# A change to a kernel

A Trainium2 kernel in Tile for eight cores. Each change is traced through the code before it is run; then its result is given, and at the end why.

## The inputs

From the reference program:

~~~python
D_MODEL = 1024
BATCH = 1
SEQ = 256
DEPTH = 2
EPS = 1e-6
HEAD_DIM = 64
ATT_HEADS = 4
ATT_WIDTH = ATT_HEADS * HEAD_DIM
DILATED_PATTERNS = ((128, 1), (512, 4), (2048, 16))
ATT_BLOCK = 128
REL_BUCKETS = 32
REL_MAX_DISTANCE = 2048
GLA_HEADS = 4
GLA_DK = 64
GLA_DV = 128
GLA_RANK = 16
GLA_TAU = 16.0
GLA_CHUNK = 64
CONV_CH = 256
CONV_WIDTH = 3
MIX_WIDTH = ATT_WIDTH + GLA_HEADS * GLA_DV + CONV_CH
SPLIT_SIZES = (ATT_WIDTH, ATT_WIDTH, ATT_WIDTH,
               GLA_HEADS * GLA_DK, GLA_HEADS * GLA_DK,
               GLA_HEADS * GLA_DV, GLA_HEADS * GLA_DV,
               GLA_RANK,
               CONV_CH, CONV_CH, CONV_CH)
IN_COLS = 3 * ATT_WIDTH + 2 * GLA_HEADS * GLA_DK + 2 * GLA_HEADS * GLA_DV + GLA_RANK + 3 * CONV_CH
FFN_DENSE = 2816
N_EXPERTS = 8
TOP_K = 2
FFN_EXPERT = 3584
N_DENSE = (DEPTH + 1) // 2
N_MOE = DEPTH // 2
kernel_name = "hybrid_dilated_gla_shortconv_moe"
_drawn_inputs = setup_float32
def setup_float32(seed: int = 0) -> dict:
    key = jax.random.key(0)
    ks = jax.random.split(key, 20)
    f32 = jnp.float32
    def nrm(k, shape, fan_in):
        return jax.random.normal(k, shape, f32) * fan_in ** -0.5
    def gain(k, shape):
        return 1.0 + 0.02 * jax.random.normal(k, shape, f32)
    return {
        "x": jax.random.normal(ks[0], (BATCH, SEQ, D_MODEL), f32),
        "w_mix_in": nrm(ks[1], (DEPTH, D_MODEL, IN_COLS), D_MODEL),
        "w_mix_out": nrm(ks[2], (DEPTH, MIX_WIDTH, D_MODEL), MIX_WIDTH),
        "g_mix": gain(ks[3], (DEPTH, D_MODEL)),
        "rel_bias": 0.2 * jax.random.normal(ks[4], (REL_BUCKETS, ATT_HEADS), f32),
        "gla_w_gate": nrm(ks[5], (DEPTH, GLA_RANK, GLA_HEADS * GLA_DK), GLA_RANK),
        "gla_b_gate": 0.1 * jax.random.normal(ks[6], (DEPTH, GLA_HEADS * GLA_DK), f32),
        "gla_g_norm": gain(ks[7], (DEPTH, GLA_DV)),
        "conv_w": nrm(ks[8], (DEPTH, CONV_WIDTH, CONV_CH), CONV_WIDTH),
        "g_ffn": gain(ks[9], (DEPTH, D_MODEL)),
        "ffn_w1": nrm(ks[10], (N_DENSE, D_MODEL, FFN_DENSE), D_MODEL),
        "ffn_w3": nrm(ks[11], (N_DENSE, D_MODEL, FFN_DENSE), D_MODEL),
        "ffn_w2": nrm(ks[12], (N_DENSE, FFN_DENSE, D_MODEL), FFN_DENSE),
        "moe_router": nrm(ks[13], (N_MOE, D_MODEL, N_EXPERTS), D_MODEL),
        "moe_w1": nrm(ks[14], (N_MOE, N_EXPERTS, D_MODEL, FFN_EXPERT), D_MODEL),
        "moe_w3": nrm(ks[15], (N_MOE, N_EXPERTS, D_MODEL, FFN_EXPERT), D_MODEL),
        "moe_w2": nrm(ks[16], (N_MOE, N_EXPERTS, FFN_EXPERT, D_MODEL), FFN_EXPERT),
        "g_final": gain(ks[17], (D_MODEL,)),
    }
def setup_float32(seed=0):
    import zlib
    import numpy as np
    out = dict(_drawn_inputs(seed))
    spreads = {}
    factors = {}
    for name, (base, spread) in spreads.items():
        noise = np.random.default_rng([zlib.crc32(name.encode()), seed]).standard_normal(out[name].shape)
        drawn = base * np.exp(spread * noise) if base else spread * noise
        out[name] = __import__('jax').numpy.asarray(drawn.astype(out[name].dtype))
    for name, factor in factors.items():
        out[name] = (out[name] * factor).astype(out[name].dtype)
    return out
def setup_inputs():
    return {k: jnp.asarray(v).astype(jnp.bfloat16) for k, v in setup_float32(0).items()}
~~~

## The kernel

This version passes the check below.

~~~python
import contextlib
import math
import numpy as np
import concourse.bass as bass
from concourse import mybir
F32 = mybir.dt.float32
F16 = mybir.dt.float16
BF = mybir.dt.bfloat16
ACT = mybir.ActivationFunctionType
ALU = mybir.AluOpType
AX = mybir.AxisListType
ENG = mybir.EngineType
GROUP = [list(range(8))]
EPS = 1e-6
CAP = 96
REST = 160
RING = 28
FALLBACK = False
WARM = 6
N_START = 5
N_FFN = 10
N_MIX = 18
MESH = ("core_a", "core_b", "hbm")
PAIR = ("core_a", "core_b")
def input_shard_spec():
    return {
        "w_mix_out": (None, None, MESH),
        "rel_bias": (None, PAIR),
        "gla_w_gate": (None, None, PAIR),
        "gla_b_gate": (None, PAIR),
        "conv_w": (None, None, PAIR),
        "g_ffn": (None, MESH),
        "g_final": (MESH,),
        "ffn_w1": (None, None, MESH),
        "ffn_w3": (None, None, MESH),
        "ffn_w2": (None, MESH, None),
        "moe_router": (None, MESH, None),
        "moe_w1": (None, MESH, None, None),
        "moe_w3": (None, MESH, None, None),
        "moe_w2": (None, MESH, None, None),
    }
def _bucket(d):
    max_exact = 16
    if d < max_exact:
        return d
    r = np.float32(np.log(np.float32(d) / np.float32(max_exact))) / np.float32(math.log(2048 / max_exact))
    return min(max_exact + int(np.float32(r) * np.float32(16)), 31)
def _tables():
    onehot = np.zeros((32, 384), np.float16)
    lnm = np.full((1, 384), -1e30, np.float32)
    for u in range(384):
        d = 255 - u
        if d < 0:
            continue
        m = (1 if d <= 128 else 0) + (1 if d % 4 == 0 else 0) + (1 if d % 16 == 0 else 0)
        if m:
            onehot[_bucket(d), u] = 1
            lnm[0, u] = math.log(m)
    s, t = np.arange(128)[:, None], np.arange(256)[None, :]
    half = np.concatenate([np.eye(128), s < t[:, :128], s <= t % 128], axis=1).astype(np.float16)
    flip = np.eye(128, dtype=np.float32)[::-1].copy()
    return onehot, lnm, half, flip
def kernel(tc, ins, outs):
    nc = tc.nc
    V, A, P, T, S = nc.vector, nc.scalar, nc.gpsimd, nc.tensor, nc.sync
    onehot_np, lnm_np, half_np, flip_np = _tables()
    with contextlib.ExitStack() as st:
        sb = st.enter_context(tc.sbuf_pool(name="sb", bufs=1))
        mw = st.enter_context(tc.sbuf_pool(name="mw", bufs=RING))
        ps = st.enter_context(tc.psum_pool(name="ps", bufs=8))
        st.enter_context(tc.manual_schedule(engines={ENG.PE, ENG.SP, ENG.Activation, ENG.DVE}))
        def tile(name, shape, dt=F32, bufs=1):
            return sb.tile(shape, dt, name=name, tag=name, bufs=bufs)
        def big(dt=F16):
            return sb.tile([128, 2048], dt, name="big", tag="big", bufs=4)
        def big8():
            return big().rearrange("p (r t) -> p r t", r=8)
        def tmp(n=256, p=128):
            return sb.tile([128, 258], F32, name="tmp", tag="tmp", bufs=12)[0:p, 0:n]
        def ring(k):
            return mw.tile([128, 2048], BF, name="w", tag="w").rearrange("p (k f) -> p k f", k=k)
        def bank(dt=F32):
            return ps.tile([128, 512 if dt == F32 else 1024], dt, name="bank", tag="bank", bufs=8)
        def act(out, in_, func, bias=0.0, scale=1.0):
            return A.activation(out=out, in_=in_, func=func, bias=bias, scale=scale)
        def ts(out, in0, s1, op0, s2=None, op1=None, eng=V):
            if op1 is None:
                return eng.tensor_scalar(out=out, in0=in0, scalar1=s1, scalar2=None, op0=op0)
            return eng.tensor_scalar(out=out, in0=in0, scalar1=s1, scalar2=s2, op0=op0, op1=op1)
        def tt(out, in0, in1, op, eng=V):
            return eng.tensor_tensor(out=out, in0=in0, in1=in1, op=op)
        def stt(out, in0, scalar, in1, op0, op1, eng=V):
            return eng.scalar_tensor_tensor(out=out, in0=in0, scalar=scalar, in1=in1, op0=op0, op1=op1)
        def const(name, arr, dt, q=A):
            t = tile(name, list(arr.shape), dt)
            q.dma_start(out=t[:], in_=nc.inline_tensor(arr, name="tab_" + name)[:, :])
            return t
        def xbuf(name, shape, dt=F16):
            t = tile(name, shape, dt)
            shared.append(t[:])
            return t[:]
        shared = []
        mg = hr2 = xbuf("xa", [128, 8, 256])
        hTb = hr = xbuf("xb", [128, 8, 256])
        recv = xbuf("xc", [128, 8, 256])
        yr2 = recv[0:80]
        sall = xbuf("sall", [8, 256], F32)
        la = xbuf("la", [128, 8, 18], F32)
        yr = xbuf("yr", [CAP, 8, 128])
        sa = xbuf("sa", [128, 8, 2], F32)
        cc = st.enter_context(tc.collective(replica_groups=GROUP, shared_outs=shared, sems=12))
        sems = list(cc.sems)
        A.preload_act_table_set("natural_log_exp_and_others")
        x_rows = big(BF).rearrange("p (t d) -> p t d", t=2)
        xin = ins["x"][0].rearrange("(t p) d -> p t d", p=128)
        for t in range(2):
            S.dma_start(out=x_rows[:, t, :], in_=xin[:, t, :])
        gm_b = tile("gm_b", [128, 8], BF)
        rb_b = tile("rb_b", [32, 1], BF)
        vec_b = tile("vec_b", [128, 40], BF)
        vec = tile("vec", [128, 40], F32)
        wg = tile("wg", [128, 2, 64], BF)
        with nc.allow_non_contiguous_dma(reason="small vectors"):
            A.dma_start(out=gm_b[:], in_=ins["g_mix"][0].rearrange("(k p) -> p k", p=128))
            half = const("half", half_np, F16)
            onehot = const("onehot", onehot_np, F16)
            A.dma_start(out=rb_b[:], in_=ins["rel_bias"][:, :])
            lnm = const("lnm", lnm_np, F32)
        vec2_b = tile("vec2_b", [128, 40], BF)
        vec2 = tile("vec2", [128, 40], F32)
        def small(col, n, src, p0=0, p1=128):
            vec_b_ = vec_b if 10 <= col < 20 else vec2_b
            with nc.allow_non_contiguous_dma(reason="small vectors"):
                S.dma_start(out=vec_b_[p0:p1, col : col + n], in_=src)
        ident, strict, causal = half[:, 0:128], half[:, 128:256], half[:, 256:512]
        pid = S.partition_id()
        j = S.snap(pid // 2)
        par = S.snap(pid % 2)
        offs = {}
        vpid = V.partition_id()
        vpar = V.snap(vpid % 2, min_val=0, max_val=1)
        def load_mix_in(l, gate=None, between=()):
            w = tile("wmix", [128, 8, 400], BF)
            wi = ins["w_mix_in"][l].rearrange("(k p) f -> p k f", p=128)
            for dst, even, odd, n in (
                (0, 768 + 64 * j, 64 * j, 64),
                (64, 2304, 2304, 16),
                (80, 1024 + 64 * j, 256 + 64 * j, 64),
                (144, 1792 + 128 * j, 2320 + 64 * j, 64),
                (208, 1856 + 128 * j, 2832 + 64 * j, 64),
                (272, 1280 + 128 * j, 512 + 64 * j, 64),
                (336, 1344 + 128 * j, 2576 + 64 * j, 64),
            ):
                if n == 16:
                    col = even
                else:
                    key = dst
                    if key not in offs:
                        offs[key] = nc.s_assert_within(S.snap(even * (1 - par) + odd * par), 0, 3024, skip_runtime_bounds_check_because="a column offset of w_mix_in for some core")
                    col = offs[key]
                load(w[:, :, dst : dst + n], wi[:, :, bass.ds(col, n)], gate)
                if dst in between:
                    between[dst]()
            return w
        def load_mix_out(l, gate=None):
            w = tile("wout", [128, 8, 128], BF)
            src = ins["w_mix_out"][l]
            load(w[:, 0:8:2], src[256:768, :].rearrange("(r p) d -> p r d", p=128), gate)
            load(w[0:64, 1:8:2], src[0:256, :].rearrange("(r p) d -> p r d", p=64), gate)
            load(w[64:128, 1:8:2], src[768:1024, :].rearrange("(r p) d -> p r d", p=64), gate)
            return w
        def load(dst, src, gate=None):
            d = S.dma_start(out=dst, in_=src)
            if gate is not None:
                tc.add_manual_dep(
                    d.ins, gate.ins.name,
                    mybir.DependencyInfo(mybir.DependencyClass.Sync, mybir.DependencyReason.DATA),
                    reason="paced load",
                )
        def moe_loads():
            while True:
                for g in range(14):
                    f = slice(256 * g, 256 * g + 256)
                    for name in ("moe_w1", "moe_w3"):
                        t = ring(8)
                        yield t, ins[name][0, 0][:, f].rearrange("(k p) f -> p k f", p=128)
                    t = ring(2)
                    yield t, ins["moe_w2"][0, 0][f, :].rearrange("(k p) f -> p k f", p=128)
        moe_iter = moe_loads()
        units = []
        halves = []
        def prefetch(n, gate=None):
            for _ in range(n):
                if not halves:
                    if len(units) == 42:
                        return
                    t, src = next(moe_iter)
                    units.append(t)
                    h = t.shape[1] // 2
                    halves.extend([(t[:, 0:h], src[:, 0:h]), (t[:, h:], src[:, h:])])
                load(*halves.pop(0), gate)
        V.memset(vec_b[:], 0.0)
        V.memset(vec2_b[:], 0.0)
        ones16 = tile("ones16", [128, 512], F16)
        V.memset(ones16[:], 1.0)
        eps = tile("eps", [128, 1])
        V.memset(eps[:], EPS)
        onesb = tile("onesb", [128, 128], BF)
        V.memset(onesb[:], 1.0)
        onesf = tile("onesf", [128, 128], F32)
        V.memset(onesf[:], 1.0)
        def warm(n):
            b = bank()
            for _ in range(n):
                T.matmul(b[:], lhsT=ones16[:, 0:128], rhs=ones16[:], start=True, stop=True)
        warm(8)
        identb = tile("identb", [128, 128], BF)
        V.tensor_copy(identb[:], ident)
        rb16 = tile("rb16", [32, 1], F16)
        V.tensor_copy(rb16[:], rb_b[:])
        brow = bank()
        T.matmul(brow[0:1, 0:384], lhsT=rb16[:], rhs=onehot[:], start=True, stop=True)
        brow_s = tile("brow_s", [1, 384])
        tt(brow_s[:], brow[0:1, 0:384], lnm[:], ALU.add)
        gm = tile("gm", [128, 8])
        V.tensor_copy(gm[:], gm_b[:])
        bscr = nc.dram_tensor("bias_rows", [1, 384], F32)
        bh = tmp()
        def smalls_a():
            small(10, 2, ins["gla_b_gate"].rearrange("l p -> p l"), 0, 64)
            S.dma_start(out=wg[64:80], in_=ins["gla_w_gate"].rearrange("l r c -> r l c"))
        def smalls_b():
            S.dma_start(out=bscr[:, :], in_=brow_s[:])
            small(12, 2, ins["gla_g_norm"].rearrange("l p -> p l"))
            small(14, 6, ins["conv_w"].rearrange("l w p -> p (l w)"), 64, 128)
            S.dma_start(out=flip[:], in_=nc.inline_tensor(flip_np, name="tab_flip")[:, :])
        def bias_rows():
            S.dma_start(out=bh, in_=bass.AP(bscr, 0, [[1, 128], [1, 256]]))
        flip = tile("flip", [128, 128])
        wm = [load_mix_in(0, between={80: smalls_a, 208: smalls_b, 336: bias_rows}), None]
        junk = tile("junk", [128, 1024], BF)
        ssx = tile("ssx", [128, 2])
        for t in range(2):
            A.activation(out=junk[:], in_=x_rows[:, t, :], func=ACT.Square, accum_out=ssx[:, t : t + 1])
        rx = tile("rx", [128, 2])
        act(rx[:], ssx[:], ACT.Ln, bias=eps[:], scale=1.0 / 1024)
        act(rx[:], rx[:], ACT.Exp, scale=-0.5)
        hT0 = big8()
        for k in range(8):
            tp = bank(BF)
            for t in range(2):
                T.transpose(tp[:, 128 * t : 128 * t + 128], x_rows[:, t, 128 * k : 128 * k + 128], identb[:])
            if k % 2 == 0:
                ts(hT0[:, k, :], tp[:, 0:256], gm[:, k : k + 1], ALU.mult)
            else:
                act(hT0[:, k, :], tp[:, 0:256], ACT.Copy, scale=gm[:, k : k + 1])
        xob = tile("xob", [128, 2, 128], BF)
        V.tensor_copy(xob[:], x_rows[:, :, bass.ds(128 * vpid, 128)])
        tpx = bank(BF)
        for t in range(2):
            T.transpose(tpx[:, 128 * t : 128 * t + 128], xob[:, t, :], identb[:])
        xT = tile("xT", [128, 256])
        V.tensor_copy(xT[:], tpx[:, 0:256])
        xTg = tile("xTg", [128, 256])
        dgs = [tmp(128), tmp(128)]
        for t in range(2):
            ts(dgs[t], ident, rx[:, t : t + 1], ALU.mult)
        rbc0 = tmp()
        wdiag = tile("wdiag", [128, 2, 3, 64], F16)
        wg8 = tile("wg8", [128, 2, 64], F16)
        bias = tile("bias", [128, 256])
        def rstd0():
            rb = bank()
            for t in range(2):
                T.matmul(rb[:, 128 * t : 128 * t + 128], lhsT=onesf[:], rhs=dgs[t], start=True, stop=True)
            V.tensor_copy(rbc0, rb[:, 0:256])
            V.tensor_copy(vec[:], vec_b[:])
            ts(wg8[64:80], wg[64:80], 8.0, ALU.mult)
            return rbc0
        def diag0():
            for l in range(2):
                for i in range(3):
                    c = 14 + 3 * l + i
                    ts(wdiag[64:128, l, i, :], half[64:128, 64:128], vec[64:128, c : c + 1], ALU.mult, eng=P)
        def bias0():
            diag0()
            bflip = bank()
            T.matmul(bflip[:, 0:256], lhsT=flip[:], rhs=bh, start=True, stop=True)
            act(bias[:], bflip[:, 0:256], ACT.Copy)
        wo = [load_mix_out(0), None]
        small(8, 2, ins["g_ffn"].rearrange("l p -> p l"))
        small(20, 1, ins["g_mix"][1, bass.ds(128 * pid, 128)].rearrange("(p o) -> p o", o=1))
        small(21, 1, ins["g_final"].rearrange("(p o) -> p o", o=1))
        small(24, 8, ins["moe_router"][0])
        fw = {}
        for name in ("ffn_w1", "ffn_w3"):
            for h in range(2):
                t = mw.tile([128, 2048], BF, name="w", tag="w")[:, 0:1408].rearrange("p (k f) -> p k f", k=4)
                load(t, ins[name][0, 512 * h : 512 * h + 512, :].rearrange("(k p) f -> p k f", p=128))
                fw[name, h] = t
        fw2 = [ring(2), ring(2)]
        load(fw2[0], ins["ffn_w2"][0, 0:256, :].rearrange("(k p) f -> p k f", p=128))
        load(fw2[1][0:96, 0, :], ins["ffn_w2"][0, 256:352, :])
        prefetch(N_START)
        def gather(pairs):
            got = []
            for d, src_, pat in pairs:
                sem = sems.pop(0)
                got.append((sem, cc.remote_dma_broadcast_einops(d, src_, remote_sem=sem, repeat=pat), d))
            for sem, inc, d in got:
                cc.wait_inc(sem, inc, acquire=[d])
        def alltoall(dst, src_):
            sem = sems.pop(0)
            inc = cc.remote_dma_broadcast_einops(dst, src_, remote_sem=sem, rearrange="R p S f -> S p R f")
            cc.wait_inc(sem, inc, acquire=[dst])
        def mix(l, hT, rstd, rcol, extra=None):
            w = wm[l]
            def proj(c0, m, p0=0):
                b = bank()
                for k in range(8):
                    T.matmul(b[p0 : p0 + m, 0:256], lhsT=w[:, k, c0 : c0 + m], rhs=hT[:, k, :], start=(k == 0), stop=(k == 7))
                return b
            def evac(out, src, scale=1.0):
                n = out.shape[0]
                p0 = out.start_partition()
                stt(out, src, scale, rbc[p0 : p0 + n, :], ALU.mult, ALU.mult)
            G = slice(0, 64)
            C = slice(64, 128)
            bg = vec[G, 10 + l : 11 + l]
            up = tile("up", [128, 258], F16)
            P.memset(up[C, 0:2], 0.0)
            if l:
                rbc = rstd()
            pq = proj(0, 80)
            if not l:
                rbc = rstd()
            qa = tile("qa", [80, 256], F16)
            evac(qa[:], pq[0:80, 0:256], scale=0.125)
            pk = proj(80, 64)
            zb = bank()
            T.matmul(zb[G, 0:256], lhsT=wg8[64:80, l, :], rhs=qa[64:80, :], start=True, stop=True)
            az, ez, lz, mz, cum, dd = (tmp() for _ in range(6))
            act(az[G], zb[G, 0:256], ACT.Abs, bias=bg)
            act(ez[G], az[G], ACT.Exp, scale=-1.0)
            act(lz[G], ez[G], ACT.Ln, bias=1.0)
            ka = tile("ka", [64, 256], F16)
            evac(ka[:], pk[G, 0:256])
            ts(mz[G], zb[G, 0:256], bg, ALU.add, 0.0, ALU.min)
            pc = proj(144, 128)
            sb_ = bank()
            T.matmul(sb_[:, 0:256], lhsT=qa[G, 128:256], rhs=ka[:, 0:256], start=True, stop=True)
            T.matmul(sb_[:, 256:384], lhsT=qa[G, 0:128], rhs=ka[:, 0:128], start=True, stop=True)
            c_sb = tile("c_sb", [128, 256], F32)
            evac(c_sb[:], pc[:, 0:256])
            vb = []
            for t in range(2):
                b = bank()
                for k in range(8):
                    T.matmul(
                        b[:, 0:128], lhsT=hT[:, k, 128 * t : 128 * t + 128], rhs=w[:, k, 272:400], start=(k == 0), stop=(k == 7)
                    )
                vb.append(b)
            if extra is not None:
                extra()
            pv = proj(336, 64, 64)
            warm(4)
            V.tensor_tensor_scan(out=cum[G], data0=mz[G], data1=lz[G], initial=0.0, op0=ALU.add, op1=ALU.subtract)
            e2 = tmp()
            act(e2, c_sb[:], ACT.Exp, scale=-1.0)
            act(e2, e2, ACT.Ln, bias=1.0)
            act(e2, e2, ACT.Exp, scale=-1.0)
            mid = cum[G, 63:256:128]
            tt(
                dd[G].rearrange("p (b t) -> p b t", b=2),
                cum[G].rearrange("p (b t) -> p b t", b=2),
                mid.unsqueeze(2).to_broadcast([64, 2, 128]),
                ALU.subtract,
            )
            rd = tile("rd", [128, 1])
            ts(dd[G], dd[G], -576.0, ALU.max, 576.0, ALU.min)
            tt(rd[G], cum[G, 191:192], cum[G, 63:64], ALU.subtract)
            eq, ek, kt, qt = (tmp() for _ in range(4))
            act(ek[G], dd[G], ACT.Exp, scale=-1.0 / 16)
            act(eq[G], dd[G], ACT.Exp, scale=1.0 / 16)
            act(rd[G], rd[G], ACT.Exp, scale=1.0 / 16)
            lg = tile("lg", [128, 384])
            mx = tile("mx", [128, 2])
            sm = tile("sm", [128, 2])
            pr = tile("pr", [128, 384], F16)
            parts = ((0, 0, 256), (1, 256, 128))
            for t, c, n in parts:
                V.tensor_tensor_reduce(
                    out=lg[:, c : c + n], in0=sb_[:, c : c + n], in1=bias[:, 256 - n : 256], scale=1.0, scalar=-3e38,
                    op0=ALU.add, op1=ALU.max, accum_out=mx[:, t : t + 1],
                )
            ts(mx[:], mx[:], -1.0, ALU.mult)
            cv = tmp()
            evac(cv[C], pv[C, 0:256])
            tt(up[C, 2:258], c_sb[0:64, :], c_sb[64:128, :], ALU.mult)
            tt(kt[G], ka[:], ek[G], ALU.mult)
            tt(qt[G], qa[G], eq[G], ALU.mult)
            kl = tile("kl", [128, 128])
            ts(kl[G], kt[G, 0:128], rd[G, 0:1], ALU.mult)
            for t, c, n in parts:
                A.activation(
                    out=pr[:, c : c + n], in_=lg[:, c : c + n], func=ACT.Exp, bias=mx[:, t : t + 1], accum_out=sm[:, t : t + 1]
                )
            v_sb = tile("v_sb", [128, 2, 128], F16)
            for t in range(2):
                act(v_sb[:, t, :], vb[t][:, 0:128], ACT.Copy, scale=rcol()[:, t : t + 1])
            yb = bank()
            for i in range(3):
                T.matmul(yb[C, 0:256], lhsT=wdiag[C, l, i, :], rhs=up[C, i : i + 256], start=(i == 0), stop=(i == 2))
            ab = bank()
            for o, lh, q in ((0, kt[G, 0:128], 0), (128, kt[G, 128:256], 128), (256, kl[G], 128)):
                T.matmul(ab[:, o : o + 128], lhsT=lh, rhs=qt[G, q : q + 128], start=True, stop=True)
            V.reciprocal(out=sm[:], in_=sm[:])
            for t, c, n in parts:
                ts(pr[:, c : c + n], pr[:, c : c + n], sm[:, t : t + 1], ALU.mult)
            at = tile("at", [128, 384], F16)
            tt(at[:, 0:256], ab[:, 0:256], causal, ALU.mult)
            act(at[:, 256:384], ab[:, 256:384], ACT.Copy)
            ptb = bank(F16)
            for i in range(3):
                T.transpose(ptb[:, 128 * i : 128 * i + 128], pr[:, 128 * i : 128 * i + 128], ident)
            ob = bank()
            T.matmul(ob[:, 0:128], lhsT=v_sb[:, 0, 0:128], rhs=at[:, 0:128], start=True, stop=True)
            T.matmul(ob[:, 128:256], lhsT=v_sb[:, 1, 0:128], rhs=at[:, 128:256], start=True, stop=False)
            T.matmul(ob[:, 128:256], lhsT=v_sb[:, 0, 0:128], rhs=at[:, 256:384], start=False, stop=True)
            pt = tile("pt", [128, 384], F16)
            V.tensor_copy(pt[:], ptb[:, 0:384])
            osq = tile("osq", [128, 256], BF)
            act(osq[:], ob[:, 0:256], ACT.Square)
            oa = bank()
            T.matmul(oa[G, 0:128], lhsT=v_sb[:, 0, 0:64], rhs=pt[:, 256:384], start=True, stop=True)
            T.matmul(oa[G, 128:256], lhsT=v_sb[:, 0, 0:64], rhs=pt[:, 0:128], start=True, stop=False)
            T.matmul(oa[G, 128:256], lhsT=v_sb[:, 1, 0:64], rhs=pt[:, 128:256], start=False, stop=True)
            sqb = bank()
            T.matmul(sqb[:, 0:256], lhsT=onesb[:], rhs=osq[:], start=True, stop=True)
            both = tile("both", [128, 2, 256], F16)
            tt(both[C, 1], yb[C, 0:256], cv[C, :], ALU.mult)
            if l == 0:
                V.tensor_copy(vec2[:], vec2_b[:])
                pre_g(8)
            sg, og, rg = tmp(), tmp(), tmp()
            stt(sg, c_sb[:], vec[:, 12 + l : 13 + l], e2, ALU.mult, ALU.mult)
            act(both[G, 1], oa[G, 0:256], ACT.Copy)
            tt(og, ob[:, 0:256], sg, ALU.mult)
            act(rg, sqb[:, 0:256], ACT.Ln, bias=eps[:], scale=1.0 / 128)
            act(rg, rg, ACT.Exp, scale=-0.5)
            tt(both[:, 0], og, rg, ALU.mult)
            mixed = tile("mixed", [128, 256], F16)
            ready = V.tensor_copy(mixed[:], both[:, bass.ds(vpar, 1), :].rearrange("p a t -> p (a t)"))
            warm(9)
            return mixed, ready
        def outproj(l, mixed, ready, n):
            gather([(mg, mixed[:], "R p f -> S p R f")])
            prefetch(n, ready)
            b = bank()
            for k in range(8):
                T.matmul(b[:, 0:256], lhsT=wo[l][:, k, :], rhs=mg[:, k, :], start=(k == 0), stop=(k == 7))
            return b
        def share_h(b, after):
            xg = tile("xg", [128, 256], F16)
            gcol = share_h.g
            warm(3)
            stt(xg[:], b[:, 0:256], vec2[:, gcol : gcol + 1], xTg[:], ALU.mult, ALU.add)
            tt(xT[:], xT[:], b[:, 0:256], ALU.add)
            sq = tile("sq", [128, 256], BF)
            act(sq[:], xT[:], ACT.Square)
            sb1 = bank()
            T.matmul(sb1[0:1, 0:256], lhsT=onesb[:, 0:1], rhs=sq[:], start=True, stop=True)
            srow = tile("srow", [1, 256])
            ready = V.tensor_copy(srow[:], sb1[0:1, 0:256])
            warm(5)
            hT = hTb
            gather([(hT, xg[:], "R p f -> S p R f"), (sall, srow[:], "R p f -> S (R p) f")])
            after(ready)
            rr = tile("rr", [128, 258])
            def rstd(cols=True):
                rb = bank()
                T.matmul(rb[:, 0:256], lhsT=onesf[0:8, :], rhs=sall, start=True, stop=True)
                for t in range(2 if cols else 0):
                    T.matmul(
                        rb[:, 256 + t : 257 + t], lhsT=sall[:, 128 * t : 128 * t + 128], rhs=onesf[0:8, 0:1], start=True, stop=True
                    )
                n = 258 if cols else 256
                act(rr[:, 0:n], rb[:, 0:n], ACT.Ln, bias=eps[:], scale=1.0 / 1024)
                act(rr[:, 0:n], rr[:, 0:n], ACT.Exp, scale=-0.5)
                return rr[:, 0:256]
            return hT, rstd, (lambda: rr[:, 256:258])
        def pre_g(gcol):
            ts(xTg[:], xT[:], vec2[:, gcol : gcol + 1], ALU.mult)
            share_h.g = gcol
        def combine(part, n, ready):
            warm(10)
            alltoall(recv, part)
            prefetch(n, ready)
            b = bank()
            for k in range(8):
                T.matmul(b[:, 0:256], lhsT=ident, rhs=recv[:, k, :], start=(k == 0), stop=(k == 7))
            return b
        def after_mix0(ready):
            wm[1] = load_mix_in(1, ready)
            wo[1] = load_mix_out(1, ready)
            prefetch(N_FFN, ready)
        mixed, ready = mix(0, hT0, rstd0, lambda: rx, extra=bias0)
        hT, rstd, rcol = share_h(outproj(0, mixed, ready, 3), after_mix0)
        pre_g(20)
        gT = tile("gT", [128, 3, 256], F16)
        rbc = rstd(False)
        fts = ((0, 128), (128, 128), (256, 96))
        pend = None
        for f, (f0, m) in enumerate(fts):
            b1, b3 = bank(), bank()
            for b, w in ((b1, "ffn_w1"), (b3, "ffn_w3")):
                for k in range(8):
                    T.matmul(
                        b[0:m, 0:256], lhsT=fw[w, k // 4][:, k % 4, f0 : f0 + m], rhs=hT[:, k, :], start=(k == 0), stop=(k == 7)
                    )
            a1, a3, s1 = tmp(), tmp(), tmp()
            tt(a1[0:m], b1[0:m, 0:256], rbc[0:m], ALU.mult)
            act(s1[0:m], a1[0:m], ACT.Exp, scale=-1.0)
            act(s1[0:m], s1[0:m], ACT.Ln, bias=1.0)
            act(s1[0:m], s1[0:m], ACT.Exp, scale=-1.0)
            if pend is not None:
                pend()
            tt(a3[0:m], b3[0:m, 0:256], rbc[0:m], ALU.mult)
            tt(a3[0:m], a3[0:m], a1[0:m], ALU.mult)
            def pend(m=m, f=f, s1=s1, a3=a3):
                tt(gT[0:m, f, :], s1[0:m], a3[0:m], ALU.mult)
        pend()
        part = big8()
        pbs = [bank() for _ in range(4)]
        for f0, f1 in ((0, 1), (1, 2), (2, 3)):
            for r in range(8):
                for f in range(f0, f1):
                    m = fts[f][1]
                    T.matmul(
                        pbs[r // 2][:, 256 * (r % 2) : 256 * (r % 2) + 256],
                        lhsT=fw2[f // 2][0:m, f % 2, 128 * r : 128 * r + 128],
                        rhs=gT[0:m, f, :],
                        start=(f == 0 and r % 2 == 0),
                        stop=(f == 2 and r % 2 == 1),
                    )
        for r in range(0, 8, 2):
            dst = part[:, r : r + 2, :].rearrange("p a b -> p (a b)")
            if r % 4 == 0:
                ready = V.tensor_copy(dst, pbs[r // 2][:])
            else:
                act(dst, pbs[r // 2][:], ACT.Copy)
        hT, rstd, rcol = share_h(combine(part, 3, ready), lambda ready: prefetch(N_MIX, ready))
        mixed, ready = mix(1, hT, rstd, rcol)
        pre_g(9)
        wrg = tile("wrg", [128, 8])
        ts(wrg[:], vec2[:, 24:32], vec2[:, 9:10], ALU.mult)
        iota = tile("iota", [128, 256])
        P.iota(iota[:], pattern=[[1, 256]], base=1, channel_multiplier=0, allow_small_or_imprecise_dtypes=True)
        b = outproj(1, mixed, ready, 3)
        tt(xT[:], xT[:], b[:, 0:256], ALU.add)
        xg = tile("xg", [128, 256], F16)
        stt(xg[:], b[:, 0:256], vec2[:, 9:10], xTg[:], ALU.mult, ALU.add)
        sq = tile("sq", [128, 256], BF)
        act(sq[:], xT[:], ACT.Square)
        lb = bank()
        for t in range(2):
            T.matmul(lb[:, 9 * t : 9 * t + 8], lhsT=xT[:, 128 * t : 128 * t + 128], rhs=wrg[:], start=True, stop=True)
        for t in range(2):
            T.matmul(lb[:, 9 * t + 8 : 9 * t + 9], lhsT=sq[:, 128 * t : 128 * t + 128], rhs=onesb[:, 0:1], start=True, stop=True)
        tp = bank(F16)
        for t in range(2):
            T.transpose(tp[:, 128 * t : 128 * t + 128], xg[:, 128 * t : 128 * t + 128], ident)
        lp = tile("lp", [128, 18])
        V.tensor_copy(lp[:], lb[:, 0:18])
        xr = tile("xr", [128, 256], F16)
        hr_ready = act(xr[:], tp[:, 0:256], ACT.Copy)
        warm(WARM)
        gather([(la, lp[:], "R p f -> S p R f"), (hr, xr[:], "R p f -> S p R f")])
        ls = tile("ls", [128, 2, 9])
        V.tensor_reduce(
            out=ls[:].rearrange("p a b -> p (a b)"), in_=la.rearrange("p r c -> p c r"), axis=AX.X, op=ALU.add
        )
        r0 = tile("r0", [128, 2])
        act(r0[:], ls[:, :, 8], ACT.Ln, bias=eps[:], scale=1.0 / 1024)
        act(r0[:], r0[:], ACT.Exp, scale=-0.5)
        top = tile("top", [128, 2, 8])
        for t in range(2):
            V.max(out=top[:, t, :], in_=ls[:, t, 0:8])
        logit = ls[:, :, 0:8]
        bc8 = lambda ap: ap.to_broadcast([128, 2, 8])
        sel = tile("sel", [128, 2, 8])
        tt(sel[:], logit, bc8(top[:, :, 1:2]), ALU.is_ge)
        sel16 = tile("sel16", [128, 2, 8], F16)
        V.tensor_copy(sel16[:], sel[:])
        pb = bank()
        T.matmul(pb[:, 0:16], lhsT=strict, rhs=sel16[:].rearrange("p a b -> p (a b)"), start=True, stop=False)
        T.matmul(pb[:, 8:16], lhsT=ones16[:, 0:128], rhs=sel16[:, 0, :], start=False, stop=True)
        T.matmul(pb[0:1, 16:24], lhsT=ones16[:, 0:1], rhs=sel16[:, 0, :], start=True, stop=False)
        T.matmul(pb[0:1, 16:24], lhsT=ones16[:, 0:1], rhs=sel16[:, 1, :], start=False, stop=True)
        pos = tile("pos", [128, 2, 8])
        stt(pos[:], pb[:, 0:16].rearrange("p (a b) -> p a b", a=2), 1.0, sel[:], ALU.add, ALU.mult)
        own = tile("own", [128, 2])
        V.tensor_copy(own[:], pos[:, :, bass.ds(vpid, 1)].rearrange("p a b -> p (a b)"))
        def weights_of_experts():
            cmax = tile("cmax", [1, 1])
            V.tensor_reduce(out=cmax[:], in_=pb[0:1, 16:24], axis=AX.X, op=ALU.max)
            V.tensor_copy(cnt[:], cmax[:])
            dif = tile("dif", [128, 2, 9])
            tt(dif[:, :, 0:8], logit, bc8(top[:, :, 0:1]), ALU.subtract)
            tt(dif[:, :, 8:9], top[:, :, 1:2], top[:, :, 0:1], ALU.subtract)
            tt(dif[:], dif[:], r0[:].unsqueeze(2).to_broadcast([128, 2, 9]), ALU.mult)
            act(dif[:], dif[:], ACT.Exp)
            den = tile("den", [128, 2, 1])
            ts(den[:], dif[:, :, 8:9], 1.0, ALU.add)
            V.reciprocal(out=den[:], in_=den[:])
            tt(wt[:], dif[:, :, 0:8], bc8(den[:]), ALU.mult)
        cnt = tile("cnt", [1, 1], mybir.dt.int32)
        wt = tile("wt", [128, 2, 8])
        def slot_weights(base, c, t):
            sw = tile("sw", [128, 8, CAP], F16, bufs=2)[:, :, 0:c]
            for e in range(8):
                ts(sw[:, e, :], iota[:, base : base + c], pos[:, t, e : e + 1], ALU.is_equal, wt[:, t, e : e + 1], ALU.mult, eng=P)
            return sw
        def flip_weights(sw, c, t, swT):
            b = bank(F16)
            for e in range(8):
                T.transpose(b[0:c, 128 * e : 128 * e + 128], sw[:, e, :], ident)
            dst = swT[0:c, t].rearrange("p e k -> p (e k)")
            if t:
                act(dst, b[0:c, :], ACT.Copy)
            else:
                V.tensor_copy(dst, b[0:c, :])
        def scatter_rows(base, c):
            swT = big().rearrange("p (t e k) -> p t e k", t=2, e=8)
            for t in range(2):
                flip_weights(slot_weights(base, c, t), c, t, swT)
            return swT
        def moe_pass(base, cap, weights, aside=()):
            sx = tile("sx", [128, 2, REST], F16)[:, :, 0:cap]
            for t in range(2):
                ts(sx[:, t, :], iota[:, base : base + cap], own[:, t : t + 1], ALU.is_equal, r0[:, t : t + 1], ALU.mult)
            hs = big()[:, 0 : 8 * cap].rearrange("p (a b) -> p a b", a=8)
            per = 512 // cap // 2 * 2
            for r in range(0, 8, per):
                n = min(per, 8 - r)
                b = bank()
                for i in range(n):
                    for t in range(2):
                        T.matmul(
                            b[:, cap * i : cap * i + cap],
                            lhsT=hr[:, r + i, 128 * t : 128 * t + 128],
                            rhs=sx[:, t, :],
                            start=(t == 0),
                            stop=(t == 1),
                        )
                src = b[:, 0 : n * cap].rearrange("p (a b) -> p a b", a=n)
                if r % 4 == 0:
                    V.tensor_copy(hs[:, r : r + n, :], src)
                else:
                    act(hs[:, r : r + n, :], src, ACT.Copy)
            yb = [bank() for _ in range(8 // per)]
            gets = []
            def second(g):
                w2 = weights[3 * g + 2]
                for i in range(2):
                    for r in range(8):
                        T.matmul(
                            yb[r // per][:, cap * (r % per) : cap * (r % per) + cap],
                            lhsT=w2[:, i, 128 * r : 128 * r + 128],
                            rhs=gets[g][:, i, :],
                            start=(g == 0 and i == 0 and r % per == 0),
                            stop=(g == 13 and i == 1 and r % per == per - 1),
                        )
            for g in range(14):
                bb = [bank(), bank()]
                o3 = 0
                n = 2 * cap
                def first(b, o, w):
                    for i in range(2):
                        for k in range(8):
                            T.matmul(
                                b[:, o + cap * i : o + cap * i + cap],
                                lhsT=w[:, k, 128 * i : 128 * i + 128],
                                rhs=hs[:, k, :],
                                start=(k == 0),
                                stop=(k == 7),
                            )
                first(bb[0], 0, weights[3 * g])
                se = tile("se", [128, 2 * REST], F32, bufs=2)[:, 0:n]
                z1, z3 = bb[0][:, 0:n], bb[1][:, o3 : o3 + n]
                act(se, z1, ACT.Exp, scale=-1.0)
                act(se, se, ACT.Ln, bias=1.0)
                act(se, se, ACT.Exp, scale=-1.0)
                tt(se, se, z1, ALU.mult)
                if g in aside:
                    aside[g]()
                if g:
                    second(g - 1)
                first(bb[1], o3, weights[3 * g + 1])
                ge = tile("ge", [128, 2 * REST], F16, bufs=3)[:, 0:n]
                tt(ge, se, z3, ALU.mult)
                gets.append(ge.rearrange("p (a b) -> p a b", a=2))
            second(13)
            yT = big()[:, 0 : 8 * cap].rearrange("p (a b) -> p a b", a=8)
            for i, b in enumerate(yb):
                src = b[:, 0 : per * cap].rearrange("p (a b) -> p a b", a=per)
                if i % 2 == 0:
                    V.tensor_copy(yT[:, per * i : per * i + per, :], src)
                else:
                    act(yT[:, per * i : per * i + per, :], src, ACT.Copy)
            return yT
        def rows_of(yT, c0, c, y):
            for h in range(2):
                b = bank(F16)
                for r in range(4):
                    T.transpose(b[0:c, 128 * r : 128 * r + 128], yT[:, 4 * h + r, c0 : c0 + c], ident)
                src = b[0:c, 0:512].rearrange("p (r d) -> p r d", r=4)
                if h:
                    act(y[:, 4:8], src, ACT.Copy)
                else:
                    V.tensor_copy(y[:, 0:4], src)
        def residual(b):
            for t in range(2):
                T.matmul(
                    b[:, 128 * t : 128 * t + 128], lhsT=xT[:, 128 * t : 128 * t + 128], rhs=identf[:], start=(t == 0), stop=False
                )
        def add_up(b, terms, last):
            for t in range(2):
                for n, (swT, y, c) in enumerate(terms):
                    for e in range(8):
                        T.matmul(
                            b[:, 128 * t : 128 * t + 128],
                            lhsT=swT[0:c, t, e, :],
                            rhs=y[:, e, :],
                            start=False,
                            stop=(last and t == 1 and n == len(terms) - 1 and e == 7),
                        )
        identf = tile("identf", [128, 128])
        gbc = tile("gbc", [128, 128])
        def final_gain():
            V.tensor_copy(identf[:], ident)
            b = bank()
            dg = tmp(128)
            ts(dg, ident, vec2[:, 21:22], ALU.mult)
            T.matmul(b[:, 0:128], lhsT=onesf[:], rhs=dg, start=True, stop=True)
            act(gbc[:], b[:, 0:128], ACT.Copy)
        sws = []
        swT = big().rearrange("p (t e k) -> p t e k", t=2, e=8)
        prefetch(84, hr_ready)
        yT = moe_pass(
            0, CAP, units, {
                0: weights_of_experts,
                1: lambda: sws.extend(slot_weights(0, CAP, t) for t in range(2)),
                6: lambda: flip_weights(sws[0], CAP, 0, swT),
                8: final_gain,
                10: lambda: flip_weights(sws[1], CAP, 1, swT),
            }
        )
        ys = tile("ys", [CAP, 8, 128], F16)
        rows_of(yT, 0, CAP, ys[:])
        xb = bank()
        residual(xb)
        warm(5)
        alltoall(yr, ys[:])
        if FALLBACK:
            n_tok = nc.values_load(cnt[0:1, 0:1], min_val=0, max_val=256)
            with tc.If(n_tok > CAP):
                again = []
                for _ in range(42):
                    t, src = next(moe_iter)
                    load(t, src)
                    again.append(t)
                yT = moe_pass(CAP, REST, again)
                ys2 = big()[0:80].rearrange("p (s f) -> p s f", s=8)
                for n in range(2):
                    rows_of(yT, 80 * n, 80, ys2[:, :, 128 * n : 128 * n + 128])
                alltoall(yr2, ys2)
                add_up(
                    xb,
                    [(scatter_rows(CAP + 80 * n, 80), yr2[:, :, 128 * n : 128 * n + 128], 80) for n in range(2)],
                    False,
                )
        add_up(xb, [(swT, yr, CAP)], True)
        x2 = xb[:, 0:256].rearrange("p (a b) -> p a b", a=2)
        sp = tile("sp", [128, 2])
        xg2 = tile("xg2", [128, 2, 128], F16)
        for t in range(2):
            A.activation(out=junk[:, 0:128], in_=x2[:, t, :], func=ACT.Square, accum_out=sp[:, t : t + 1])
        tt(xg2[:], x2, gbc[:].unsqueeze(1).to_broadcast([128, 2, 128]), ALU.mult)
        gather([(sa, sp[:], "R p f -> S p R f"), (hr2, xg2[:].rearrange("p a b -> p (a b)"), "R p f -> S p R f")])
        s2 = tile("s2", [128, 2])
        V.tensor_reduce(out=s2[:], in_=sa.rearrange("p r c -> p c r"), axis=AX.X, op=ALU.add)
        act(s2[:], s2[:], ACT.Ln, bias=eps[:], scale=1.0 / 1024)
        act(s2[:], s2[:], ACT.Exp, scale=-0.5)
        of = big(BF).rearrange("p (t d) -> p t d", t=2)
        for t in range(2):
            for h in range(2):
                ts(
                    of[:, t, 512 * h : 512 * h + 512].rearrange("p (r d) -> p r d", r=4),
                    hr2[:, 4 * h : 4 * h + 4, 128 * t : 128 * t + 128],
                    s2[:, t : t + 1],
                    ALU.mult,
                )
                q = A if h else S
                q.dma_start(
                    out=outs[0][0, 128 * t : 128 * t + 128, 512 * h : 512 * h + 512], in_=of[:, t, 512 * h : 512 * h + 512]
                )
~~~

## The check

Each version is built for the chip and then run in the instruction-level simulator with its race detector on. The run must end, and the outputs must be finite and agree with the reference within bounds. A version can fail by a data race, a semaphore race, a deadlock, NaN or inf, wrong values, a read of memory that it has not written, or a refusal by the build. The simulator fills memory that was never written with NaN and refuses most reads of bytes that still belong to an earlier tile. Tile gives a tile its slot at its first write; tiles of one tag take their slots in the order in which the code first writes them, while other ready work may be reordered; a deadlock over slots is found when the kernel is built.

## Change 1, to the kernel above

~~~diff
--- before.py
+++ after.py
@@ -15,7 +15,7 @@
 CAP = 96
 REST = 160
 RING = 28
-FALLBACK = False
+FALLBACK = True
 WARM = 6
 N_START = 5
 N_FFN = 10
@@ -79,6 +79,8 @@
             return sb.tile([128, 258], F32, name="tmp", tag="tmp", bufs=12)[0:p, 0:n]
         def ring(k):
             return mw.tile([128, 2048], BF, name="w", tag="w").rearrange("p (k f) -> p k f", k=k)
+        def spare():
+            return mw.tile([128, 2048], F16, name="w16", tag="w")
         def bank(dt=F32):
             return ps.tile([128, 512 if dt == F32 else 1024], dt, name="bank", tag="bank", bufs=8)
         def act(out, in_, func, bias=0.0, scale=1.0):
@@ -108,7 +110,7 @@
         la = xbuf("la", [128, 8, 18], F32)
         yr = xbuf("yr", [CAP, 8, 128])
         sa = xbuf("sa", [128, 8, 2], F32)
-        cc = st.enter_context(tc.collective(replica_groups=GROUP, shared_outs=shared, sems=12))
+        cc = st.enter_context(tc.collective(replica_groups=GROUP, shared_outs=shared, sems=13))
         sems = list(cc.sems)
         A.preload_act_table_set("natural_log_exp_and_others")
         x_rows = big(BF).rearrange("p (t d) -> p t d", t=2)
@@ -617,7 +619,7 @@
         cnt = tile("cnt", [1, 1], mybir.dt.int32)
         wt = tile("wt", [128, 2, 8])
         def slot_weights(base, c, t):
-            sw = tile("sw", [128, 8, CAP], F16, bufs=2)[:, :, 0:c]
+            sw = tile("sw", [128, 8, max(CAP, 80)], F16, bufs=2)[:, :, 0:c]
             for e in range(8):
                 ts(sw[:, e, :], iota[:, base : base + c], pos[:, t, e : e + 1], ALU.is_equal, wt[:, t, e : e + 1], ALU.mult, eng=P)
             return sw
@@ -631,7 +633,7 @@
             else:
                 V.tensor_copy(dst, b[0:c, :])
         def scatter_rows(base, c):
-            swT = big().rearrange("p (t e k) -> p t e k", t=2, e=8)
+            swT = spare().rearrange("p (t e k) -> p t e k", t=2, e=8)
             for t in range(2):
                 flip_weights(slot_weights(base, c, t), c, t, swT)
             return swT
@@ -771,7 +773,7 @@
                     load(t, src)
                     again.append(t)
                 yT = moe_pass(CAP, REST, again)
-                ys2 = big()[0:80].rearrange("p (s f) -> p s f", s=8)
+                ys2 = spare()[0:80].rearrange("p (s f) -> p s f", s=8)
                 for n in range(2):
                     rows_of(yT, 80 * n, 80, ys2[:, :, 128 * n : 128 * n + 128])
                 alltoall(yr2, ys2)
~~~

### Trace

1. The hunks in order.
   - `FALLBACK = True` compiles the `if FALLBACK:` block: `values_load` of `cnt`, a `tc.If`, 42 more "w" tiles, a second `moe_pass`, an `alltoall` and an `add_up`.
   - `spare()` adds a [128, 2048] F16 tile on tag "w" of pool `mw`.
   - `sems=13` replaces 12.
   - `sw` is shaped `max(CAP, 80)`.
   - `scatter_rows` and `ys2` move from tag "big" to tag "w".

2. Semaphores. `gather` and `alltoall` pop one per transfer: outproj 0 takes 1, share_h 2, combine 1, share_h 2, outproj 1 1, `la`/`hr` 2 and `yr` 1, which makes 10. The fallback takes 1 (11) and `sa`/`hr2` take 2 (13). The list is emptied exactly, and each transfer has its own semaphore, so no wait can be met by another's increments.

3. Can cores branch differently, leaving one waiting in the fallback `alltoall`? `cnt` derives from `pb[0:1, 16:24]`, which counts `sel16`, which comes from `ls`, the reduction of the gathered `la` in the same order on every core. The operands are equal, so the decision is equal. `weights_of_experts` writes `cnt` at g=0 of the main pass, before the load; it is int32, and 256 bounds it.

4. Is the branch taken? The old version drops every slot beyond 96 and passes, which suggests no expert exceeds 96, though a small error could hide within the bounds. Both paths are therefore examined.

5. Space. `max(96, 80)` is 96, so `sw` is unchanged. `spare` takes 2048·2 = 4096 bytes, as a BF ring tile does. No tag grows.

6. Ring of 28. After 42 main units `moe_loads` loops through `while True` and yields 42 more. Loads 1 to 28 of `again` need the main units released, and their last reader, `second(13)`, precedes the If. Load 29 needs `again[0]`, read by `first` at g=0 on PE; SP waits for PE, while PE needs only load 1 for that read. Load 42 needs `again[13]`, read at g=4. No cycle appears. The main `prefetch(84, hr_ready)` likewise writes its loads ahead of the reads.

7. Spare tiles. First writes on "w" run `again` 1–42, `ys2`, then two `swT`. `ys2` and the two scatters need the slots of `again[14]` to `again[16]`, used in groups 4 and 5. All reads precede `rows_of`, so nothing waits on a later instruction.

8. Tag "big", 4 slots. In the If the main `swT` stays live, with the second `hs` and `yT`; the main `hs` and `yT` have had their last reads. Three live tiles fit, and `of` comes after the add_up.

9. PSUM for cap 160. `per = 512 // 160 // 2 * 2` = 2, so `yb` has 4 banks, each 320 of 512 columns. `xb` is one more, leaving three for `bb`. At g=1 `bb[0]` is written, then the `yb` four through `second(0)`, then `bb[1]`. Group 0's two banks have readers before that, so slots free up. In `second`, `start` falls on r%2==0 of the first trip only and `stop` on the last. As the Trainium skill's PSUM page states, a first matmul clears the bits of its whole bank, so the odd r overwrites and later trips add.

10. Open group in `xb`: `residual` starts only at t=0; the fallback `add_up` uses `start=False, stop=False`, and the final one closes it. Does a fallback matmul clear `xb`'s bits? `xb` holds its own slot until read, so other starts hit other banks.

11. Shapes. `sx` is REST=160 wide; `iota[:, 96:256]` fits. `hs` and `yT` take 1280 of 2048 columns; `se` and `ge` take 320. Scatter bases 96 and 176 with 80 end at 256. Transposes give `b[0:80, 0:1024]` F16, exactly 2 KiB. `ys2` is [80, 8, 256], matching `yr2 = recv[0:80]`; both 128-column halves are written by both h trips. The scatter `swT` is written and read on rows 0:80 for both t.

12. Could a peer's write to `recv` meet the old reads in `combine`? Every core has since sent data depending on that sum, and the `la`/`hr` gathers are waited on. `hr` still holds its rows: its last remote write is that gather, and `hr2` is `xa`.

13. `slot_weights` on GPSIMD touches SBUF only; its two `sw` slots were read at g=6 and g=10. How collectives inside `tc.If` are built is not in the printed lines, so no fault is taken from it.

14. No fault found. The riskiest new access is the spare "w" write after 42 loads, closed by the `again` reads ending in `moe_pass` first. The forecast is a pass, with the conditional collective as the residual doubt.

Verdict before the run: it passes the check (chance of passing: 77 in 100).

### Result

The version passed the check.

## Why change 1 passed

A near version deadlocked:

~~~text
concourse.bass_interp.DeadlockException: Deadlock detected!
Tile big_2048 (needed by I-1960, BassTileConditionalBlock from kernel.py::767) is waiting for a slot of tag 'big' (without tag= or offset=, a tile's tag is its name) of pool 'sb' (bufs=4); only 1 of that tag's slots is held (by big_975), but this control-flow block can't start until as many are free as its body uses.
If the tiles on a line above must be live at the same time, raise bufs= for their tag or give some of them another tag.
Core 0, ins I-3017, InstMatmult from kernel.py::731 deadlocked waiting for instruction I-1960, BassTileConditionalBlock from kernel.py::767 to start in instruction I-3017
[cut]
~~~

From that version to this one:

~~~diff
--- before.py
+++ after.py
@@ -80,4 +80,6 @@
         def ring(k):
             return mw.tile([128, 2048], BF, name="w", tag="w").rearrange("p (k f) -> p k f", k=k)
+        def spare():
+            return mw.tile([128, 2048], F16, name="w16", tag="w")
         def bank(dt=F32):
             return ps.tile([128, 512 if dt == F32 else 1024], dt, name="bank", tag="bank", bufs=8)
@@ -632,5 +634,5 @@
                 V.tensor_copy(dst, b[0:c, :])
         def scatter_rows(base, c):
-            swT = big().rearrange("p (t e k) -> p t e k", t=2, e=8)
+            swT = spare().rearrange("p (t e k) -> p t e k", t=2, e=8)
             for t in range(2):
                 flip_weights(slot_weights(base, c, t), c, t, swT)
@@ -772,5 +774,5 @@
                     again.append(t)
                 yT = moe_pass(CAP, REST, again)
-                ys2 = big()[0:80].rearrange("p (s f) -> p s f", s=8)
+                ys2 = spare()[0:80].rearrange("p (s f) -> p s f", s=8)
                 for n in range(2):
                     rows_of(yT, 80 * n, 80, ys2[:, :, 128 * n : 128 * n + 128])
~~~

The tight place is tag "big", with `bufs=4`. The rule comes from the near version's message about tag "big": where, as with "big" here, the body uses no tile of the tag written before the block, a control-flow block cannot start until as many slots of that tag are free as its body uses. The main `swT` is written before `tc.If` and read after it by `add_up(xb, [(swT, yr, CAP)], True)`, so it holds one slot across the block and three remain.

In the passing version the body takes only `hs` and `yT` from "big", and two fit in three. The near version's body also took `ys2` and two scatter `swT` tiles from "big", five in all on four slots. The message reports one slot held, by big_975, which by the code is that main `swT`, the only "big" tile written before the block and still read after it. Its release needs the final `add_up`, which comes after block I-1960, and the block waits for the slot. I-3017, a matmul that waits for the block, is likely in that `add_up`.

`spare()` moves those three tiles to tag "w". Nothing is held there across the block: the last reader of the main units is `second(13)`, before the If, and the later final `add_up` reads no "w" tile. The body's 42 loads and three spares then rotate through 28 slots. Loads 29 to 42 are written ahead of the `moe_pass` reads that free their slots, but PE reaches those reads with earlier loads only; the readers that free the spares' slots come earlier in the code.

On a chip. No chip run of this version is shown, and a pass in the simulator leaves that open.

The trace in hindsight. Step 8 decided it, with the main `swT`, `hs` and `yT` making three live tiles on four slots; it did not state the block-start rule, under which two needed meet three free. Step 14 ranks the "w" writes as riskiest, whereas the near run broke on "big".

Step 13 rested on left-out lines about collectives in `tc.If`. The way the tools build a collective lessens that doubt: `cc.wait_inc`, as `alltoall` calls it here in the arm, only declares a count, and readers of `yr2` in the arm wait for that arm's count. Step 4's suggestion that no expert exceeds 96 is a guess; the result does not show whether the branch was taken.

To carry over. When a change enables a Tile conditional block, count per tag the slots its body uses (at most `bufs`, since 45 "w" tiles on 28 slots passed here) and the slots held by tiles written before the block and read after it that the body does not use; the block starts only if the tag's other slots cover the body's use.
